# A change to a kernel

A Trainium2 kernel in raw Bass. Each change is traced through the code before it is run; then its result is given, and at the end why.

## The inputs

From the reference program:

~~~python
D_MODEL = 1024
BATCH = 1
SEQ = 256
DEPTH = 2
D_FF = 2816
NORM_EPS = 1e-6
NSA_HEADS = 8
NSA_KV_HEADS = 2
NSA_GROUP = NSA_HEADS // NSA_KV_HEADS
NSA_HEAD_DIM = 64
CMP_BLOCK = 32
CMP_STRIDE = 16
SEL_BLOCK = 64
SEL_TOPK = 16
WINDOW = 512
Q_BLOCK = 128
ROPE_THETA = 10000.0
FORCE_SCORE = 1e4
SSD_HEADS = 16
SSD_HEAD_DIM = 64
SSD_D_INNER = SSD_HEADS * SSD_HEAD_DIM
SSD_GROUPS = 2
SSD_STATE = 128
SSD_CONV = 4
SSD_CHUNK = 128
SSD_NORM_EPS = 1e-5
RWKV_HEAD_DIM = 64
RWKV_HEADS = D_MODEL // RWKV_HEAD_DIM
DECAY_LORA = 64
AAA_LORA = 64
GATE_LORA = 160
RWKV_GN_EPS = 64e-5
N_EVEN = (DEPTH + 1) // 2
N_ODD = DEPTH // 2
NSA_Q_W = NSA_HEADS * NSA_HEAD_DIM
NSA_KV_W = NSA_KV_HEADS * NSA_HEAD_DIM
SSD_XBC = SSD_D_INNER + 2 * SSD_GROUPS * SSD_STATE
IN_SPLITS = (NSA_Q_W, NSA_KV_W, NSA_KV_W, NSA_KV_W, NSA_KV_W, NSA_KV_W, NSA_KV_W,
             NSA_HEADS * 3, SSD_D_INNER, SSD_XBC, SSD_HEADS)
IN_WIDTH = sum(IN_SPLITS)
MIX_OUT_WIDTH = NSA_Q_W + SSD_D_INNER
def setup_inputs(seed=0):
    out = dict(first_inputs(seed))
    for name, value in second_inputs(seed + 1).items():
        if name != "x":
            out[name + "_2"] = value
    return out
def setup_inputs(seed=0):
    import zlib
    import numpy as np
    out = dict(_drawn_inputs(seed))
    spreads = {}
    factors = {'a_cmp_pe_k': 8.0,
     'a_cmp_pe_v': 8.0,
     'c_w1': 8.0,
     'c_w2': 8.0,
     'c_ln_b': 3.984,
     'norm_g_2': 6.185,
     'lam_q2_2': 8.0,
     'subln_g_2': 8.0,
     'final_g_2': 2.672}
    for name, (base, spread) in spreads.items():
        noise = np.random.default_rng([zlib.crc32(name.encode()), seed]).standard_normal(out[name].shape)
        drawn = base * np.exp(spread * noise) if base else spread * noise
        out[name] = __import__('jax').numpy.asarray(drawn.astype(out[name].dtype))
    for name, factor in factors.items():
        out[name] = (out[name] * factor).astype(out[name].dtype)
    return out
~~~

## The kernel

This version passes the check below. Parts that the changes do not touch are left out, as marked.

~~~python
import numpy as np
import concourse.bass as bass
from concourse import mybir
from contextlib import ExitStack
F32 = mybir.dt.float32
ALU = mybir.AluOpType
ACT = mybir.ActivationFunctionType
AX = mybir.AxisListType.X
P = 128
S = 256
T = S // P
D = 1024
KD = D // P
F = 2816
NPAIR = F // (2 * P)
META = 16
# ... lines 17 to 20 left out
NH, NKV = 8, 2
NCMP = (S - 32) // 16 + 1
# ... lines 23 to 29 left out
NROW_A, NROW_B = 124, 104
# ... lines 31 to 89 left out
    def wide(w, c0, n=256):
# ... lines 91 to 100 left out
    for layer in range(2):
# ... lines 102 to 146 left out
    for layer in range(2):
# ... lines 148 to 154 left out
def model_kernel(nc, d, out, stop=None):
    ctx = ExitStack()
    with ctx:
# ... lines 158 to 164 left out
        hT = sb("hT", [P, KD, L2])
        gains = sb("gains", [P, 12, D])
        cst = sb("cst", [P, NCONST])
        colA = sb("colA", [P, NROW_A])
        colB = sb("colB", [P, NROW_B])
        small = sb("small", [P, 512])
        arena = sb("arena", [P, 18656])
        more = sb("more", [P, 2048])
        ps = ctx.enter_context(nc.psum_tensor("ps", [P, 8, 512], F32))
        def const(name, rows=P):
            o, n = CONST[name]
            return cst[0:rows, o:o + n]
        ident, ones = const("ident"), const("ones")
# ... lines 178 to 188 left out
        slot_used = sem("slot_used")
# ... lines 190 to 216 left out
        def dlink(dve, ins):
            ins.then_inc(dve_step, 1)
            dve.wait_ge(dve_step, dve_link())
# ... lines 220 to 222 left out
        def group(o, pairs, frees=0):
            for i, (l, r) in enumerate(pairs):
                last = nc.tensor.matmul(o, l, r, start=(i == 0), stop=(i == len(pairs) - 1))
                if i == 0 and frees:
                    last.then_inc(slot_used, int(frees))
            return last
# ... lines 229 to 232 left out
        def slot8(n, w=256):
            return ring[:, n % NSLOT, 0:KD * w].rearrange("p (k n) -> p k n", k=KD)
# ... lines 235 to 238 left out
        def load_slot(sp, n):
            if n >= NSLOT:
                sp.wait_ge(slot_used, n - NSLOT + 1)
# ... lines 242 to 253 left out
        x_new, x_rooted, xn_done, h_raw, h_lo, h_hi = sem("x_new"), sem("x_rooted"), sem("xn_done"), sem("h_raw"), sem("h_lo"), sem("h_hi")
# ... lines 255 to 257 left out
        pe_h, pe_x, pe_m = Turn(), Turn(), Turn()
        eps1, eps4 = const("eps")[:, 0:1], const("eps")[:, 3:4]
# ... lines 260 to 265 stand in the diff
            if n > 1:
                need_h(pe, n - 1)
            for k in range(KD):
                m = nc.tensor.transpose(ps[:, b + k // 4, (k % 4) * P:(k % 4 + 1) * P], xn[:, t, k * P:(k + 1) * P], ident)
                if k % 4 == 3:
                    m.then_inc(h_raw, 1)
        def trans_meta_pe(pe):
            pe.wait_ge(xm_done, pe_m())
            for k in range(KD):
                m = nc.tensor.transpose(ps[:, 4, 384 + k * META:384 + (k + 1) * META], XMN[:, k * P:(k + 1) * P], ident[0:META, 0:META])
            m.then_inc(hm_raw, 1)
        def h_cols(t):
            return slice(META + t * P, META + (t + 1) * P)
        def h_out_dve(dve, t, col, b=6):
            dve.wait_ge(h_raw, 2 * dve_h() - 1)
            nc.vector.tensor_tensor(hT[:, 0:4, h_cols(t)], ps[:, b, :].rearrange("p (k n) -> p k n", k=4),
                                    col[:, 0:4].rearrange("p (k o) -> p k o", o=1).broadcast_to([P, 4, P]), ALU.mult).then_inc(h_lo, 1)
        def h_out_act(act, t, col, b=6):
# ... lines 284 to 286 left out
            m.then_inc(h_hi, 1)
        def meta_out_dve(dve, col):
            dve.wait_ge(hm_raw, dve_m.n)
            nc.vector.tensor_tensor(hT[:, :, 0:META], ps[:, 4, 384:384 + KD * META].rearrange("p (k n) -> p k n", k=KD),
                                    col.rearrange("p (k o) -> p k o", o=1).broadcast_to([P, KD, META]), ALU.mult).then_inc(h_meta, 1)
        def x_norm_act(act, t, first=False):
# ... lines 293 to 295 left out
            nc.scalar.activation(x_ss[:, t:t + 1], x_ss[:, t:t + 1], ACT.Sqrt, scale=1.0 / D, bias=eps1).then_inc(x_rooted, 1)
# ... lines 297 to 300 left out
        def meta_norm_act(act, new):
# ... lines 302 to 304 left out
            nc.scalar.activation(m_ss, m_ss, ACT.Sqrt, scale=1.0 / D, bias=eps1[0:META]).then_inc(m_rooted, 1)
# ... lines 306 to 313 left out
        def y_root_act(act, t, i, post):
            act.wait_ge(y_bias_in, act_b())
            nc.scalar.activation(y_root[:, t:t + 1], y_ss[:, 2 * t + i:2 * t + i + 1], ACT.Sqrt, scale=y_scale(post),
                                 bias=y_bias[:, t:t + 1]).then_inc(y_rooted, 1)
# ... lines 318 to 405 left out
        def product_pe(pe, s0, nk, lag, lhs, meta=False, ready=lambda k: None, amid=lambda: None, final=False, ahead=0, banks=lambda: None):
# ... lines 407 to 413 left out
            def meta_rows():
                for k in range(nk):
                    for g in range(4):
# ... lines 417 to 419 left out
                        if k == 2 and g == 0:
                            m.then_inc(slot_used, 1)
# ... lines 422 to 428 left out
            for k in range(nk - lag):
# ... lines 430 to 434 left out
                if k % 2 == 1 and not (meta and k == 1):
                    m.then_inc(slot_used, 1)
            for t in tiles:
# ... lines 438 to 445 left out
                for k in range(nk - lag, nk):
# ... lines 447 to 453 left out
                    if t == T - 1 and k % 2 == 1 and k < nk - 1:
                        m.then_inc(slot_used, 1)
                m.then_inc(y_done, 1)
            pe.drain().then_inc(slot_used, 1)
# ... lines 458 to 480 left out
        def ffn_pe(pe, call, between):
            s0, c0 = at[("ffn", call)], NPAIR * call
            def product(o, left, right):
                for k in range(4):
                    m = nc.tensor.matmul(o, left[:, k, :], right[:, k, :], start=(k == 0), stop=(k == 3))
                    if k == 0:
                        first = m
                return first, m
            def direct(t):
                for w in range(2):
# ... lines 491 to 496 stand in the diff
                                m.then_inc(slot_used, 1)
                    if t == 1:
                        m.then_inc(gu_done, 1)
            def raw_first(q):
# ... lines 501 to 504 left out
                for w in range(2):
                    take_slot(pe, n + w)
                    first, m = product(gu_a[:, w, 0], w_part(n + w, 0, 0), h_part(0, 0))
                    if w == 0 and q > 1:
                        first.then_inc(slot_used, 1)
# ... lines 510 to 516 left out
            def mixed_first(q):
                n, u = s0 + 2 * q, 10 * call + q - 1
                gu_a, gu_b = gu_banks(q)
                for i, v in ((1, 0), (2, 1), (3, 2)):
                    pe.wait_ge(h_sums, 4 * call + i)
                    for w in range(2):
                        pe.wait_ge(w_sums, 8 * u + 2 * v + w + 1)
                        left = (w_diff[q % 2][w][:, 0], w_part(n + w, 1, 0), w_diff[q % 2][w][:, 1])[v]
                        first, m = product(gu_a[:, w, i], left, h_diff[:, v])
                        if q == 1 and i == 1 and w == 0:
                            first.then_inc(slot_used, 1)
                m.then_inc(gu_half, 1)
            def mixed_second(q):
# ... lines 530 to 532 left out
                for w in range(2):
                    pe.wait_ge(w_sums, 8 * u + 7 + w)
                    first, m = product(gu_b[:, w, 1], w_diff[q % 2][w][:, 2], h_part(1, 1))
                    if w == 1:
                        first.then_inc(slot_used, 1)
                    first, m = product(gu_b[:, w, 2], w_part(n + w, 1, 1), h_diff[:, 3])
# ... lines 539 to 543 left out
                               5: (4, b[:, 0, 512:1024]), 6: (5, d_p[:, 1]), 7: (1, d_p[:, 0])}[i]
                return nc.tensor.matmul(ps[:, BANK[i], :], hid[p][:, left, :], right, start=(p == 0), stop=(p == LAST))
            def down_ready(p):
# ... lines 547 to 560 stand in the diff
            pe.wait_ge(hidden, c0 + 1)
            for q in range(2, NPAIR):
                raw_first(q)
# ... lines 564 to 566 left out
            for p in range(LATE):
# ... lines 568 to 570 left out
                for i in (7, 4, 6, 5, 1, 2, 3):
# ... lines 572 to 576 left out
                    if i == 7:
                        m.then_inc(slot_used, 1)
            for i in ORDER:
                for p in range(LATE, NPAIR):
# ... lines 581 to 585 left out
                    if (i == 1 and p == LATE) or (i == 3 and p < LAST) or (i == 6 and p == LATE):
                        m.then_inc(slot_used, 1)
                m.then_inc(dn_done, 1)
        def ffn_act(act, call, post_col, meta, b1=6):
            c0 = NPAIR * call
            act.wait_ge(gu_done, 2 * c0 + 1)
            nc.scalar.activation(gate_s, ps[:, 4, :], ACT.Silu).then_inc(silu_done, 1)
            for q in range(1, NPAIR):
# ... lines 594 to 596 left out
                act.wait_ge(hidden, c0 + q)
                nc.scalar.activation(gu_e[:, :, 1:6:4], gu_a[:, :, 0:2], ACT.Copy).then_inc(a_copied, 1)
# ... lines 599 to 604 left out
            nc.scalar.activation(e1, ps[:, BANK[1], :], ACT.Copy).then_inc(e_copied, 1)
            act.wait_ge(dn_done, 7 * call + DONE[5])
            nc.scalar.activation(e5, ps[:, BANK[5], :], ACT.Copy).then_inc(e_copied, 1)
# ... lines 608 to 632 left out
        def down_sums(dve, call, p):
# ... lines 634 to 637 left out
            if p >= 5:
                dve.wait_ge(slot_used, n - 4)
# ... lines 640 to 645 left out
        def ffn_dve(dve, call, post_col, gain, meta, b1=6, early=lambda dve, part: None):
            c0 = NPAIR * call
# ... lines 648 to 810 left out
        def prep_dve(dve):
            dve.wait_ge(row_t, 1)
            nc.vector.tensor_copy(colA[:, 0:8], ps[:, 7, 0:8]).then_inc(col_in, 1)
# ... lines 814 to 833 left out
        gates = gsm[:, 80:128].rearrange("p (t h c) -> p t h c", t=T, c=3)
        cmx = gsm[:, 128:144]
# ... lines 836 to 842 left out
        XP = 3 + S
        xpad = arena[:, 5888:5888 + 4 * XP].rearrange("p (i n) -> p i n", i=4)
        cmE = arena[:, 16300:18348].rearrange("p (q h n) -> p q h n", q=4, h=4)
        xc = arena[:, 6924:9996].rearrange("p (i n) -> p i n", i=12)
# ... lines 847 to 851 left out
        pcmp = arena[:, 11180:11692].rearrange("p (t h n) -> p t h n", t=T, h=NH)
        zsig = arena[:, 11180:11692].rearrange("p (b n) -> p b n", b=2)
        pcT = arena[:, 11692:12204].rearrange("p (t g n) -> p t g n", t=T, g=2)
        prob = arena[:, 12204:15276].rearrange("p (b g c n) -> p b g c n", b=3, g=2, c=2)
        probT = arena[:, 15276:16300]
        seg = arena[:, 12204:16300].rearrange("p (q h t n) -> p q h t n", q=4, h=4, t=T)
        ssd_rows = nc.dram_tensor("ssd_rows", (SH, S), F32, kind="Internal").ap()
        xsig = arena[:, 16300:16812].rearrange("p (b n) -> p b n", b=2)
# ... lines 860 to 866 left out
        mf_ready, mf_taken, m_zero, m_roped = sem("mf_ready"), sem("mf_taken"), sem("m_zero"), sem("m_roped")
        blk_ready, cid_ready, cid_done = sem("blk_ready"), sem("cid_ready"), sem("cid_done")
        pc_in, pc_exp, pc_done, pct_ready, pct_done = sem("pc_in"), sem("pc_exp"), sem("pc_done"), sem("pct_ready"), sem("pct_done")
        gate_done, dt_in, dt_log, dA_ready, dec_in, dec_done = (sem("gate_done"), sem("dt_in"), sem("dt_log"), sem("dA_ready"),
                                                                 sem("dec_in"), sem("dec_done"))
        conv_done, conv_sig, xc_ready, z_sig, z_ready = sem("conv_done"), sem("conv_sig"), sem("xc_ready"), sem("z_sig"), sem("z_ready")
        mx_ready, mx_taken, xdd_ready = sem("mx_ready"), sem("mx_taken"), sem("xdd_ready")
        seg_in, seg_exp, seg_out, cme_exp = sem("seg_in"), sem("seg_exp"), sem("seg_out"), sem("cme_exp")
# ... lines 875 to 877 left out
        TILES = EARLY + [("xbc", i) for i in range(12)] + [("z", i) for i in range(8)]
        TURN = {f: n + 1 for n, f in enumerate(TILES)}
# ... lines 880 to 883 left out
        JOBS = {7: [("cum",)],
# ... lines 885 to 887 left out
                16: [("y", 0), ("y", 1)],
                17: [("y", 2), ("y", 3)],
# ... lines 890 to 910 stand in the diff
        def m_bank(n):
            return ps[:, (2 if n in (3, 4) else 4) + n % 2, :]
        def byhead(a):
            return a.rearrange("p (h n) -> p h n", n=64)
        def perhead(a):
            return a.rearrange("p (h o) -> p h o", o=1).broadcast_to([a.shape[0], a.shape[1], 64])
        def mixer_pe(pe):
            s = at["mixer"]
            hk = lambda k: hT[:, k, META:]
            n0 = pe_u.n
            pe_u.n += len(UNITS)
            def tile_turn(f):
                if TURN[f] > 4:
                    pe.wait_ge(mf_taken, TURN[f] - 2)
# ... lines 925 to 932 stand in the diff
                    m = group(b[:, t * width:(t + 1) * width],
                              [(hT[:, k, META + t * P:META + (t + 1) * P], w[:, k, c0:c0 + width]) for k in range(KD)], frees and t == 0)
                m.then_inc(mf_ready, 1)
# ... lines 936 to 940 left out
            def rotate(r):
                if r == "kv":
                    pe.wait_ge(mf_taken, TURN["kv", 1])
                    m = group(turn_d()[0:64, :], [(const("rot", 64)[:, 0:64], kv[0:64, :, :])])
                else:
# ... lines 946 to 958 stand in the diff
                s += frees
                if frees and e >= 4:
                    take_slot(pe, s)
                if f[0] in ("vs", "vw"):
                    token_tile(f, slot8(s), P, P, frees)
# ... lines 964 to 970 stand in the diff
                    rotate(ROT[e])
            s += 1
# ... lines 973 to 975 left out
            for l in range(32):
                for hs in (slice(0, 64), slice(64, P)):
                    m = nc.tensor.matmul(ps[hs, 6, 0:30], w1[hs, l, :], blk[hs, l, :, :], start=(l == 0), stop=(l == 31),
                                         skip_group_check=True)
                    if l == 0 and hs.start == 0:
                        m.then_inc(slot_used, 1)
            m.then_inc(cid_ready, 1)
            s += 1
            for p in range(STEPS):
# ... lines 985 to 990 left out
                if p == STEPS - 1:
                    pe.drain().then_inc(slot_used, 1)
                if p == 1:
                    pe.wait_ge(cid_done, 1)
                    group(turn_d()[:, 0:30], [(w2k, cid[0:64, :, 0:NCMP])]).then_inc(to_dve, 1)
# ... lines 996 to 1018 left out
                if 0 <= u < len(UNITS):
# ... lines 1020 to 1023 left out
                    for c in range(2):
                        for g in range(2):
                            gs = slice(g * 64, g * 64 + 64)
# ... lines 1027 to 1039 stand in the diff
                    n = n0 + u + 1
                    pe.wait_ge(pt_copied, n)
                    if u == 0:
                        pe.wait_ge(pct_done, 1)
# ... lines 1044 to 1046 left out
                    for c, k in parts:
                        for g in range(2):
                            gs = slice(g * 64, g * 64 + 64)
                            col = ((2 * g + (c or 0)) * (t + 1) + k) * P
                            left, right = (vband[:, j, gs], pcT[:, t, g, :]) if c is None else (vtok[:, k, c, gs], probT[:, col:col + P])
# ... lines 1052 to 1055 left out
                if 0 <= u < len(UNITS):
# ... lines 1057 to 1061 left out
                    for g in range(2):
                        for c in range(2):
                            for k in range(t + 1):
                                col = ((2 * g + c) * (t + 1) + k) * P
# ... lines 1066 to 1071 stand in the diff
                for job in JOBS.get(p, []):
                    x_job_pe(pe, job)
            pe.wait_ge(o_taken, n0 + len(UNITS))
            pe.wait_ge(pt_copied, n0 + len(UNITS))
            def ready(k):
                if k == 4:
                    x_job_pe(pe, ("norm", 1))
                if k >= 4:
                    pe.wait_ge(mb_ready, k - 3)
            product_pe(pe, at["mixer_out"], 12, 6, lambda k, t: (mA[:, k] if k < 4 else mB[:, k - 4])[:, t * P:(t + 1) * P], ready=ready,
                       amid=lambda: trans_pe(pe, 0), ahead=4, banks=lambda: pe.wait_ge(mx_taken, len(XJOB)))
        def x_job_pe(pe, job):
            kind = job[0]
            if kind == "norm":
# ... lines 1086 to 1090 left out
                group(ps[:, 6, 0:S], [(ones, zr[:, 4 * g + i, :]) for i in range(4)]).then_inc(nm_ready, 1)
# ... lines 1092 to 1102 left out
            elif kind == "xT":
                t, q = job[1:]
                pe.wait_ge(xc_ready, 4 * q + 4)
                for i in range(4):
                    m = nc.tensor.transpose(b[:, i * P:(i + 1) * P], xc[:, 4 * q + i, t * P:(t + 1) * P], ident)
            elif kind == "btok":
                pe.wait_ge(xc_ready, 12)
# ... lines 1110 to 1135 left out
        def mixer_act(act):
            n0 = act_u.n
            act_u.n += len(UNITS)
            def tile_in(f):
                act.wait_ge(mf_ready, TURN[f])
# ... lines 1141 to 1159 left out
            nc.scalar.activation(cid[:, :, 0:NCMP], ps[:, 6, 0:30].rearrange("p (h n) -> p h n", h=2), ACT.Silu).then_inc(cid_done, 1)
            nc.scalar.preload_act_table_set(LN_EXP)
            act.wait_ge(mf_taken, TURN["gl", 0])
            gv = gates[:, :, :, :].rearrange("p t h c -> p t (h c)")
            alink(act, nc.scalar.activation(gv, glog[:, :, 0:24], ACT.Exp, scale=-1.0))
            sigmoid_of(gv).then_inc(gate_done, 1)
            nc.scalar.activation(nega, a_log, ACT.Exp)
            for p in range(STEPS):
                f = TILES[len(EARLY) + p]
                b = tile_in(f)
                if f[0] == "xbc":
# ... lines 1171 to 1176 stand in the diff
                    if i >= 2:
                        act.wait_ge(z_ready, i - 1)
                    nc.scalar.activation(zr[:, i, :], b, ACT.Copy)
                    nc.scalar.activation(zsig[:, i % 2, :], b, ACT.Exp, scale=-1.0).then_inc(mf_taken, 1)
                    act.wait_ge(mf_taken, TURN[f])
                    sigmoid_of(zsig[:, i % 2, :]).then_inc(z_sig, 1)
                if p == 0:
                    act.wait_ge(dt_in, 1)
                    alink(act, nc.scalar.activation(sp_b, sp_a, ACT.Abs))
                    alink(act, nc.scalar.activation(sp_b, sp_b, ACT.Exp, scale=-1.0))
                    nc.scalar.activation(sp_b, sp_b, ACT.Ln, bias=1.0).then_inc(dt_log, 1)
# ... lines 1188 to 1196 stand in the diff
                    act.wait_ge(pt_ready, n)
                    if u > 0:
# ... lines 1199 to 1204 stand in the diff
                    act.wait_ge(sc_masked, n)
                    for g in range(2):
                        for c in range(2):
                            m = nc.scalar.activation(prob[:, n % 3, g, c, 0:w], prob[:, n % 3, g, c, 0:w], ACT.Exp,
                                                     bias=astat[:, n % 3, 2 * g + c:2 * g + c + 1],
                                                     accum_out=astat[:, n % 3, 4 + 2 * g + c:5 + 2 * g + c])
                    m.then_inc(exp_done, 1)
                if 1 <= p <= 12:
                    i = p - 1
                    act.wait_ge(conv_done, i + 1)
                    if i >= 2:
                        act.wait_ge(xc_ready, i - 1)
                    alink(act, nc.scalar.activation(xsig[:, i % 2, :], xc[:, i, :], ACT.Exp, scale=-1.0))
                    sigmoid_of(xsig[:, i % 2, :]).then_inc(conv_sig, 1)
                for job in ACT_JOBS.get(p, []):
                    x_job_act(act, job)
            x_job_act(act, ("norm", 1))
        def x_job_act(act, job):
            if job[0] == "cum":
                act.wait_ge(dec_in, 1)
                nc.scalar.activation(dec, dec, ACT.Exp).then_inc(dec_done, 1)
# ... lines 1226 to 1231 stand in the diff
                act.wait_ge(seg_in, q + 1)
                for t in range(T):
                    for h in range(4):
                        m = nc.scalar.activation(seg[:, q, h, t, :], seg[:, q, h, t, :], ACT.Exp, bias=nacs[:, t, 4 * q + h:4 * q + h + 1])
                    m.then_inc(seg_exp, 1)
            elif job[0] == "y":
# ... lines 1238 to 1240 left out
            elif job[0] == "norm":
# ... lines 1242 to 1244 left out
                nc.scalar.activation(xc[:, 4 * g, :], xc[:, 4 * g, :], ACT.Exp, scale=-0.5).then_inc(nm_done, 1)
        def mixer_dve(dve):
# ... lines 1247 to 1275 left out
            dve.wait_ge(mf_taken, TURN["gl", 0])
# ... lines 1277 to 1279 left out
            def x_job(job):
# ... lines 1281 to 1286 left out
                if kind == "seg":
                    q = job[1]
                    for t in range(T):
                        dve.wait_ge(seg_exp, 2 * q + t + 1)
# ... lines 1291 to 1297 stand in the diff
                    return
                if kind == "norm":
                    g = job[1]
                    dve.wait_ge(nm_done, g + 1)
                    for i in range(4 * g, 4 * g + 4):
                        nc.vector.scalar_tensor_tensor(mB[:, i, :], mB[:, i, :], colA[:, 108 + i:109 + i], xc[:, 4 * g, :],
# ... lines 1304 to 1335 left out
            for p in range(STEPS):
                f = TILES[len(EARLY) + p]
                u = p - U0
                if 0 <= u < len(UNITS):
# ... lines 1340 to 1344 left out
                    pr = prob[:, n % 3, :, :, 0:w]
                    msk = qmask[:, L2 - w:].rearrange("p (a b n) -> p a b n", a=1, b=1).broadcast_to([P, 2, 2, w])
# ... lines 1347 to 1360 stand in the diff
                    nc.vector.tensor_copy(kcmp, next_d()[:, 0:30]).then_inc(dve_out, 1)
                    b = next_d()
# ... lines 1363 to 1372 left out
                if p == 2:
                    dve.wait_ge(m_zero, 2)
                    madd = const("cmpadd").rearrange("p (t o n) -> p t o n", t=T, o=1).broadcast_to([P, T, 4, NCMP])
                    for g in range(2):
                        m = nc.vector.tensor_tensor(pcmp[:, :, 4 * g:4 * g + 4, 0:NCMP],
                                                    next_d()[:, 0:8 * NCMP].rearrange("p (t h n) -> p t h n", t=T, h=4), madd, ALU.add)
                        m.then_inc(dve_out, 1)
                    dve.wait_ge(dve_out, dve_d.n)
                    pv = pcmp[:, :, :, 0:NCMP]
# ... lines 1382 to 1410 stand in the diff
                    n, w = n0 + u + 1, (t + 1) * P
                    rec = astat[:, n % 3, 8:12]
                    rec2 = rec.rearrange("p (g c) -> p g c", g=2)
                    pr = prob[:, n % 3, :, :, 0:w]
                    dve.wait_ge(exp_done, n)
                    dlink(dve, nc.vector.reciprocal(rec, astat[:, n % 3, 4:8]))
                    if u == 0:
                        dve.wait_ge(gate_done, 1)
                    dlink(dve, nc.vector.tensor_tensor(rec2, rec2, gates[:, t, j::4, 1:3], ALU.mult))
                    nc.vector.tensor_tensor(pr, pr, rec.rearrange("p (g c o) -> p g c o", g=2, o=1).broadcast_to([P, 2, 2, w]), ALU.mult)\
# ... lines 1421 to 1424 left out
        def mixer_pool(pool):
            pool.wait_ge(xn_done, 4)
            nc.gpsimd.memset(xpad[:, :, 0:3], 0.0).then_inc(m_zero, 1)
            pool.wait_ge(m_zero, 1)
            nc.gpsimd.memset(pcmp[:, :, :, :].rearrange("p t h n -> p (t h n)"), 0.0).then_inc(m_zero, 1)
# ... lines 1430 to 1436 left out
            for q in range(4):
                if q == 0:
                    pool.wait_ge(pt_ready, len(UNITS))
                elif q == 3:
                    pool.wait_ge(o_ready, len(UNITS))
                nc.gpsimd.dma_start(seg[:, q].rearrange("p h t n -> p h (t n)"),
# ... lines 1443 to 1449 stand in the diff
        def grow(i):
            return gains[:, i:i + 2, :].rearrange("p a (k n) -> p (a k) n", n=S)
# ... lines 1452 to 1504 left out
        def rwkv_pe(pe):
# ... lines 1506 to 1518 left out
            def norm_product(j):
                pe.wait_ge(act_out, job["k", j])
                n = turn_d("ss", j)
                group(bank_d(n)[:, 0:S], [(const("blockones"), w_c[:, j, :])]).then_inc(to_dve, 1)
# ... lines 1523 to 1537 left out
            first = [turn_a("k", j) for j in range(4)]
# ... lines 1539 to 2212 left out
        FT = [(kind, i) for a in "df" for half in range(2) for kind in (a + "q", a + "k", a + "v") for i in (2 * half, 2 * half + 1)]
        FT += [(kind, i) for kind in ("dz", "fz") for i in range(4)]
        FT[1], FT[2] = FT[2], FT[1]
        FT[7], FT[8] = FT[8], FT[7]
        QK = {"dq": 0, "dk": 4, "fq": 8, "fk": 12}
        POS = {ft: p for p, ft in enumerate(FT)}
        f_ready, f_taken, x_ready, x_taken = sem("f_ready"), sem("f_taken"), sem("x_ready"), sem("x_taken")
# ... lines 2220 to 2226 left out
        def f_bank(layer, n):
            i = n - 36 * layer
            return ps[:, (i - 1 if layer == 0 else i - 3) if i in (3, 4) else 4 + n % 2, :]
# ... lines 2230 to 2253 left out
        def hybrid_pe(pe, layer):
# ... lines 2255 to 2258 left out
            raw_n, v_n = {}, {}
# ... lines 2260 to 2269 left out
            need_h(pe, pe_h.n)
            pe.wait_ge(h_meta, layer + 1)
            for p in range(4):
                if p < 2:
                    take_slot(pe, s + p)
                raw_n[FT[p]] = n = f_turn()
                fc = slice(f_cols(layer, FT[p][0]).start, META + P)
# ... lines 2277 to 2287 stand in the diff
                slot, half = (s + p % 2, (p - 6) // 2) if paired else (s, p % 2)
                if p in (6, 7) or (p % 2 == 0 and not paired):
                    take_slot(pe, slot)
                raw_n[FT[p]] = n = f_turn()
                fc = f_cols(layer, FT[p][0])
                group(f_bank(layer, n)[:, fc], [(slot8(slot)[:, k, half * P:(half + 1) * P], hT[:, k, fc]) for k in range(KD)],
                      frees={4: 2, 8: 0, 9: 1, 10: 2}.get(p, 1 - p % 2)).then_inc(f_ready, 1)
                if p == 9:
                    s += 3
                elif p % 2 == 1 and not paired:
                    s += 1
                if p == len(FT) - 1:
                    pe.drain().then_inc(slot_used, 1)
# ... lines 2301 to 2309 left out
                if kind in ("dv", "fv"):
                    pe.wait_ge(f_taken, raw_n[kind, i])
# ... lines 2312 to 2315 left out
                if p in steps:
# ... lines 2317 to 2323 left out
                    else:
                        pe.wait_ge(f_taken, raw_n["fk", i])
# ... lines 2326 to 2359 left out
                if p - 1 in norms:
# ... lines 2361 to 2363 left out
                    group(f_bank(layer, n)[:, lo:L2], [(ones, hsq[:, h % 2, lo:])]).then_inc(f_ready, 1)
            pe.wait_ge(f_taken, pe_f.n)
            product_pe(pe, at[("hybrid_out", layer)], KD, 5, lambda k, t: hmT[:, k, q_cols(t)], meta=layer == 0,
                       ready=lambda k: pe.wait_ge(hm_ready, KD * layer + k + 1), amid=lambda: between_pe(pe, layer == 0, layer == 0),
                       final=layer == 1)
        def hybrid_act(act, layer):
# ... lines 2370 to 2373 left out
            for p in range(len(FT)):
# ... lines 2375 to 2377 left out
                fc = f_cols(layer, kind)
# ... lines 2379 to 2405 left out
                if p in steps:
# ... lines 2407 to 2410 left out
                    for c in range(2):
                        m = nc.scalar.activation(prob_of(layer, n)[0:r, c, 0:w], prob_of(layer, n)[0:r, c, 0:w], ACT.Exp,
                                                 bias=hstat[0:r, b, c:c + 1], accum_out=hstat[0:r, b, 2 + c:3 + c])
# ... lines 2414 to 2422 left out
        def hybrid_dve(dve, layer):
# ... lines 2424 to 2434 left out
            for p in range(len(FT)):
# ... lines 2436 to 2450 left out
                if p in steps:
# ... lines 2452 to 2460 left out
                    if kind == "d":
                        bias = q_mask(t).rearrange("p (o n) -> p o n", o=1).broadcast_to([r, 2, w])
                    else:
                        if i == 0:
                            dve.wait_ge(bias_ready, dve_b())
                        bias = bias_of(t)[:, 2 * i:2 * i + 2, :]
                    dlink(dve, nc.vector.tensor_tensor(pr, ps[0:r, 0:2, 0:w], bias, ALU.add))
                    nc.vector.tensor_reduce(hstat[0:r, b, 0:2], pr, AX, ALU.max, negate=True).then_inc(sc_masked, 1)
                if p in rot_steps:
                    kind, i = FT[rot_steps[p]]
                    fc = f_cols(layer, kind)
# ... lines 2472 to 2521 left out
        def hybrid_pool(pool, layer):
# ... lines 2523 to 2527 left out
            for p in ROT_TILES:
                kind, i = FT[p]
                fc = f_cols(layer, kind)
# ... lines 2531 to 2654 left out
~~~

## The check

Each version is built for the chip and then run in the instruction-level simulator with its race detector on. The run must end, and the outputs must be finite and agree with the reference within bounds. A version can fail by a data race, a semaphore race, a deadlock, NaN or inf, wrong values, a read of memory that it has not written, or a refusal by the build. The simulator fills memory that was never written with NaN and refuses most reads of bytes that still belong to an earlier tile.

## Change 1, to the kernel above

~~~diff
--- before.py
+++ after.py
@@ -260,6 +260,11 @@
         def need_h(eng, n):
             eng.wait_ge(h_lo, n)
             eng.wait_ge(h_hi, n)
+        def need_part(pe, k):
+            if k == 0:
+                pe.wait_ge(h_lo, pe_h.n)
+            elif k == 4:
+                pe.wait_ge(h_hi, pe_h.n)
         def trans_pe(pe, t, b=6):
             n = pe_h()
             pe.wait_ge(xn_done, n)
@@ -491,6 +496,8 @@
                     take_slot(pe, s0 + w)
                     for i in range(2):
                         for k in range(KD):
+                            if w == 0 and i == 0:
+                                need_part(pe, k)
                             m = nc.tensor.matmul(ps[:, 4 + w, 256 * i + P * t:256 * i + P * (t + 1)], slot8(s0 + w)[:, k, i * P:(i + 1) * P],
                                                  hT[:, k, h_cols(t)], start=(k == 0), stop=(k == KD - 1))
                             if t == 1 and w == 1 and i == 0 and k == 0:
@@ -547,14 +554,12 @@
                 take_slot(pe, s0 + 2 * NPAIR + p)
                 pe.wait_ge(hid_sums, 4 * (c0 + p) + 4)
                 pe.wait_ge(d_sums, 4 * (c0 + p) + 4)
-            need_h(pe, pe_h.n)
             direct(0)
             if call > 0:
                 pe.wait_ge(x_new, {1: 4, 2: 6, 3: 10}[call])
             raw_first(1)
             trans_pe(pe, 1)
             raw_second(1)
-            need_h(pe, pe_h.n)
             direct(1)
             mixed_first(1)
             mixed_second(1)
@@ -890,21 +895,23 @@
                 18: [("y", 4), ("y", 5), ("norm", 0)],
                 19: [("y", 6), ("y", 7)]}
         ACT_JOBS = {7: [("cum",)],
-                    14: [("cme", 0), ("cme", 1)],
-                    15: [("seg", 0), ("cme", 2)],
-                    16: [("seg", 1), ("y", 0), ("y", 1), ("cme", 3)],
-                    17: [("seg", 2), ("y", 2), ("y", 3)],
-                    18: [("seg", 3), ("y", 4), ("y", 5), ("norm", 0)],
+                    13: [("cme", 1), ("cme", 2), ("cme", 0)],
+                    14: [("seg", 0), ("cme", 3), ("seg", 1)],
+                    15: [("seg", 2)],
+                    16: [("y", 0), ("y", 1), ("seg", 3)],
+                    17: [("y", 2), ("y", 3)],
+                    18: [("y", 4), ("y", 5), ("norm", 0)],
                     19: [("y", 6), ("y", 7)]}
         DVE_JOBS = {7: [("cum",)],
                     12: [("z", 0), ("xT", 0, 0), ("xT", 0, 1)],
                     13: [("z", 1), ("xT", 1, 0), ("xT", 1, 1), ("btok",)],
                     14: [("z", 2), ("cb",), ("st", 0), ("st", 1)],
-                    15: [("z", 3), ("seg", 0)],
-                    16: [("y", 0), ("y", 1), ("z", 4), ("seg", 1)],
-                    17: [("y", 2), ("y", 3), ("z", 5), ("seg", 2)],
-                    18: [("y", 4), ("y", 5), ("z", 6), ("seg", 3)],
+                    15: [("seg", 0), ("z", 3), ("seg", 1)],
+                    16: [("y", 0), ("y", 1), ("z", 4), ("seg", 2)],
+                    17: [("y", 2), ("y", 3), ("z", 5), ("seg", 3)],
+                    18: [("y", 4), ("y", 5), ("z", 6)],
                     19: [("norm", 0), ("y", 6), ("z", 7), ("y", 7)]}
+        CME = {q: n + 1 for n, q in enumerate((1, 2, 0, 3))}
         XJOB = {j: n + 1 for n, j in enumerate(j for p in sorted(JOBS) for j in JOBS[p] if j[0] != "norm")}
         def x_bank(n):
             return ps[:, (1, 7, 0)[n % 3], :]
@@ -925,8 +932,17 @@
                 return m_bank(TURN[f])
             def feature_tile(f, w, c0, frees=False):
                 group(tile_turn(f)[:, 0:S], [(w[:, k, c0:c0 + P], hk(k)) for k in range(KD)], frees).then_inc(mf_ready, 1)
-            def half_tile(f, w, c0, t, frees=False):
-                return group(m_bank(TURN[f])[:, t * P:(t + 1) * P], [(w[:, k, c0:c0 + P], hT[:, k, h_cols(t)]) for k in range(KD)], frees)
+            def half_tile(f, w, c0, t, frees=False, first=False, amid=lambda: None):
+                for k in range(KD):
+                    if first:
+                        need_part(pe, k)
+                    if k == 4:
+                        amid()
+                    m = nc.tensor.matmul(m_bank(TURN[f])[:, t * P:(t + 1) * P], w[:, k, c0:c0 + P], hT[:, k, h_cols(t)],
+                                         start=(k == 0), stop=(k == KD - 1))
+                    if k == 0 and frees:
+                        m.then_inc(slot_used, 1)
+                return m
             def token_tile(f, w, c0, width, frees=False):
                 b = tile_turn(f)
                 for t in range(T):
@@ -946,13 +962,10 @@
                     pe.wait_ge(mf_taken, TURN[("q", r) if r < 4 else (("ks", "kw")[r - 4], 0)])
                     m = group(turn_d()[:, 0:S], [(const("rot"), fm[:, r, :])])
                 m.then_inc(to_dve, 1)
-            need_h(pe, pe_h.n)
             for e, f in enumerate(EARLY[0:4]):
                 if e % 2 == 0:
                     take_slot(pe, s + e // 2)
-                half_tile(f, slot8(s + e // 2), f[1] % 2 * P, 0)
-            trans_pe(pe, 1)
-            need_h(pe, pe_h.n)
+                half_tile(f, slot8(s + e // 2), f[1] % 2 * P, 0, first=e == 0, amid=(lambda: trans_pe(pe, 1)) if e == 3 else lambda: None)
             done = {1, 3, 5, 7, 9, 10}
             for e, f in enumerate(EARLY):
                 frees = e - 1 in done
@@ -964,7 +977,7 @@
                 elif f[0] == "gl":
                     token_tile(f, slot8(s), 0, 40, frees)
                 elif e < 4:
-                    half_tile(f, slot8(s), f[1] % 2 * P, 1, frees).then_inc(mf_ready, 1)
+                    half_tile(f, slot8(s), f[1] % 2 * P, 1, frees, first=e == 0).then_inc(mf_ready, 1)
                 else:
                     feature_tile(f, slot8(s), f[1] % 2 * P, frees)
                 if e in ROT:
@@ -1027,13 +1040,6 @@
                             m = nc.tensor.matmul(ps[:, g, c * 256:c * 256 + w], fm[gs, j, t * P:(t + 1) * P], fm[gs, 4 + c, 0:w],
                                                  start=True, stop=True, skip_group_check=True)
                     m.then_inc(sc_ready, 1)
-                if p == 5:
-                    pe.wait_ge(pc_done, 1)
-                    for t in range(T):
-                        for g in range(2):
-                            m = nc.tensor.transpose(ps[:, 7, (2 * t + g) * P:(2 * t + g + 1) * P],
-                                                    pcmp[:, t, 4 * g:4 * g + 4, :].rearrange("p h n -> p (h n)"), ident)
-                    m.then_inc(pct_ready, 1)
                 u = p - U0 - 3
                 if 0 <= u < len(UNITS):
                     t, j = UNITS[u]
@@ -1066,6 +1072,13 @@
                                 m = nc.tensor.transpose(ps[:, 2 + col // 512, col % 512:col % 512 + P],
                                                         prob[:, n % 3, g, c, k * P:(k + 1) * P], ident)
                     m.then_inc(pt_ready, 1)
+                if p == 5:
+                    pe.wait_ge(pc_done, 1)
+                    for t in range(T):
+                        for g in range(2):
+                            m = nc.tensor.transpose(ps[:, 7, (2 * t + g) * P:(2 * t + g + 1) * P],
+                                                    pcmp[:, t, 4 * g:4 * g + 4, :].rearrange("p h n -> p (h n)"), ident)
+                    m.then_inc(pct_ready, 1)
                 if p == 12:
                     pe.wait_ge(sc_masked, n0 + len(UNITS))
                     pe.wait_ge(pct_done, 1)
@@ -1171,6 +1184,7 @@
                     if p >= 4:
                         act.wait_ge(conv_done, p - 3)
                     act.wait_ge(m_zero, 1)
+                    nc.scalar.activation(xc[:, p, :], b, ACT.Identity, scale=colA[:, 84 + p:85 + p], bias=colA[:, 96 + p:97 + p])
                     nc.scalar.activation(xpad[:, p % 4, 3:XP], b, ACT.Copy).then_inc(mf_taken, 1)
                 else:
                     i = f[1]
@@ -1188,9 +1202,6 @@
                 if p == 3:
                     act.wait_ge(pc_in, 1)
                     nc.scalar.activation(pcmp[:, :, :, 0:NCMP], pcmp[:, :, :, 0:NCMP], ACT.Exp).then_inc(pc_exp, 1)
-                if p == 5:
-                    act.wait_ge(pct_ready, 1)
-                    nc.scalar.activation(pcT[:, :, :, :].rearrange("p t g n -> p (t g n)"), ps[:, 7, :], ACT.Copy).then_inc(pct_done, 1)
                 u = p - U0 - 2
                 if 0 <= u < len(UNITS):
                     n, cols = n0 + u + 1, 512 * (UNITS[u][0] + 1)
@@ -1199,6 +1210,9 @@
                         act.wait_ge(o_ready, n - 1)
                     nc.scalar.activation(probT[:, 0:cols], ps[:, 2:4, :].rearrange("p a n -> p (a n)")[:, 0:cols], ACT.Copy)\
                         .then_inc(pt_copied, 1)
+                if p == 5:
+                    act.wait_ge(pct_ready, 1)
+                    nc.scalar.activation(pcT[:, :, :, :].rearrange("p t g n -> p (t g n)"), ps[:, 7, :], ACT.Copy).then_inc(pct_done, 1)
                 u = p - U0
                 if 0 <= u < len(UNITS):
                     n, w = n0 + u + 1, (UNITS[u][0] + 1) * P
@@ -1226,6 +1240,8 @@
             elif job[0] == "cme":
                 q = job[1]
                 act.wait_ge(raw_in[q], 16)
+                if q == 0:
+                    act.wait_ge(xc_ready, 12)
                 nc.scalar.activation(cmE[:, q, :, :], seg[:, q, :, 1, :], ACT.Exp).then_inc(cme_exp, 1)
             elif job[0] == "seg":
                 q = job[1]
@@ -1291,7 +1307,7 @@
                         s4 = seg[:, q, :, t, :]
                         nc.vector.tensor_tensor(s4, s4, cb[:, 2 * t + q // 2, :].rearrange("p (o n) -> p o n", o=1).broadcast_to([P, 4, P]),
                                                 ALU.mult).then_inc(seg_out, 1)
-                    dve.wait_ge(cme_exp, q + 1)
+                    dve.wait_ge(cme_exp, CME[q])
                     e = cmE[:, q, :, :]
                     nc.vector.tensor_tensor(e, e, xc[:, 10 + q // 2, P:S].rearrange("p (o n) -> p o n", o=1).broadcast_to([P, 4, P]),
                                             ALU.mult).then_inc(seg_out, 1)
@@ -1347,14 +1363,30 @@
                     dlink(dve, nc.vector.tensor_tensor(pr, ps[:, 0:2, :].rearrange("p g (c n) -> p g c n", c=2)[:, :, :, 0:w], msk, ALU.add))
                     nc.vector.tensor_reduce(astat[:, n % 3, 0:4].rearrange("p (g c) -> p g c", g=2), pr, AX, ALU.max,
                                             negate=True).then_inc(sc_masked, 1)
+                if 2 <= p <= 13:
+                    i = p - 2
+                    dve.wait_ge(conv_sig, i + 1)
+                    nc.vector.tensor_tensor(xc[:, i, :], xc[:, i, :], xsig[:, i % 2, :], ALU.mult).then_inc(xc_ready, 1)
+                if p == 4:
+                    dve.wait_ge(pc_exp, 1)
+                    dve.wait_ge(gate_done, 1)
+                    pv = pcmp[:, :, :, 0:NCMP]
+                    mul = const("cmpmul").rearrange("p (t o n) -> p t o n", t=T, o=1).broadcast_to([P, T, NH, NCMP])
+                    over = cmx.rearrange("p (t h o) -> p t h o", t=T, o=1).broadcast_to([P, T, NH, NCMP])
+                    cm2 = cmx.rearrange("p (t h) -> p t h", t=T)
+                    dlink(dve, nc.vector.tensor_tensor(pv, pv, mul, ALU.mult))
+                    dlink(dve, nc.vector.tensor_reduce(cm2, pv, AX, ALU.add))
+                    dlink(dve, nc.vector.tensor_scalar(cmx, cmx, 1e-30, None, ALU.max))
+                    dlink(dve, nc.vector.reciprocal(cmx, cmx))
+                    dlink(dve, nc.vector.tensor_tensor(cm2, cm2, gates[:, :, :, 0], ALU.mult))
+                    nc.vector.tensor_tensor(pv, pv, over, ALU.mult).then_inc(pc_done, 1)
                 if f[0] == "xbc":
                     dve.wait_ge(mf_taken, TURN[f])
                     dve.wait_ge(m_zero, 1)
                     cw = lambda c: colA[:, 48 + 12 * c + p:49 + 12 * c + p]
-                    dlink(dve, nc.vector.tensor_scalar(xc[:, p, :], xpad[:, p % 4, 0:S], cw(0), colA[:, 96 + p:97 + p], ALU.mult, ALU.add))
-                    for c in range(1, 4):
+                    for c in range(3):
                         m = nc.vector.scalar_tensor_tensor(xc[:, p, :], xpad[:, p % 4, c:c + S], cw(c), xc[:, p, :], ALU.mult, ALU.add)
-                        if c < 3:
+                        if c < 2:
                             dlink(dve, m)
                     m.then_inc(conv_done, 1)
                 if p == 1:
@@ -1382,29 +1414,12 @@
                     over = cmx.rearrange("p (t h o) -> p t h o", t=T, o=1).broadcast_to([P, T, NH, NCMP])
                     dlink(dve, nc.vector.tensor_reduce(cmx.rearrange("p (t h) -> p t h", t=T), pv, AX, ALU.max))
                     nc.vector.tensor_tensor(pv, pv, over, ALU.subtract).then_inc(pc_in, 1)
-                if p == 4:
-                    dve.wait_ge(pc_exp, 1)
-                    dve.wait_ge(gate_done, 1)
-                    pv = pcmp[:, :, :, 0:NCMP]
-                    mul = const("cmpmul").rearrange("p (t o n) -> p t o n", t=T, o=1).broadcast_to([P, T, NH, NCMP])
-                    over = cmx.rearrange("p (t h o) -> p t h o", t=T, o=1).broadcast_to([P, T, NH, NCMP])
-                    cm2 = cmx.rearrange("p (t h) -> p t h", t=T)
-                    dlink(dve, nc.vector.tensor_tensor(pv, pv, mul, ALU.mult))
-                    dlink(dve, nc.vector.tensor_reduce(cm2, pv, AX, ALU.add))
-                    dlink(dve, nc.vector.tensor_scalar(cmx, cmx, 1e-30, None, ALU.max))
-                    dlink(dve, nc.vector.reciprocal(cmx, cmx))
-                    dlink(dve, nc.vector.tensor_tensor(cm2, cm2, gates[:, :, :, 0], ALU.mult))
-                    nc.vector.tensor_tensor(pv, pv, over, ALU.mult).then_inc(pc_done, 1)
                 u = p - U0 - 3
                 if 0 <= u < len(UNITS):
                     t, j = UNITS[u]
                     n = n0 + u + 1
                     dve.wait_ge(o_ready, n)
                     nc.vector.tensor_copy(mA[:, j, t * P:(t + 1) * P], ps[:, 6, 0:P]).then_inc(o_taken, 1)
-                if 1 <= p <= 12:
-                    i = p - 1
-                    dve.wait_ge(conv_sig, i + 1)
-                    nc.vector.tensor_tensor(xc[:, i, :], xc[:, i, :], xsig[:, i % 2, :], ALU.mult).then_inc(xc_ready, 1)
                 u = p - U0
                 if 0 <= u < len(UNITS):
                     t, j = UNITS[u]
@@ -1443,7 +1458,7 @@
                                     ssd_rows[4 * q:4 * q + 4, :].rearrange("(o h) n -> o h n", o=1).broadcast_to([P, 4, S])).then_inc(raw_in[q], 16)
             mask = const("segmask").rearrange("p (a b n) -> p a b n", a=1, b=1).broadcast_to([P, 4, T, P])
             for q in range(4):
-                pool.wait_ge(cme_exp, q + 1)
+                pool.wait_ge(cme_exp, CME[q])
                 nc.gpsimd.tensor_tensor(seg[:, q], seg[:, q], mask, ALU.add).then_inc(seg_in, 1)
         def wide8(o):
             return arena[:, o:o + 2048].rearrange("p (k n) -> p k n", k=KD)
@@ -2277,11 +2292,14 @@
                 group(f_bank(layer, n)[:, fc], [(slot8(s + p % 2)[:, k, (p // 2) * P:(p // 2 + 1) * P], hT[:, k, fc]) for k in range(KD)])
                 if p == 2 - layer:
                     trans_pe(pe, 1)
-            need_h(pe, pe_h.n)
             for p in range(4):
                 fc = slice(META + P, L2)
-                group(f_bank(layer, raw_n[FT[p]])[:, fc],
-                      [(slot8(s + p % 2)[:, k, (p // 2) * P:(p // 2 + 1) * P], hT[:, k, fc]) for k in range(KD)]).then_inc(f_ready, 1)
+                for k in range(KD):
+                    if p == 0:
+                        need_part(pe, k)
+                    m = nc.tensor.matmul(f_bank(layer, raw_n[FT[p]])[:, fc], slot8(s + p % 2)[:, k, (p // 2) * P:(p // 2 + 1) * P],
+                                         hT[:, k, fc], start=(k == 0), stop=(k == KD - 1))
+                m.then_inc(f_ready, 1)
             s += 2
             for p in range(4, len(FT)):
                 paired = 6 <= p <= 9
~~~

### Trace

1. The hunks in order.
- `need_part`: new helper that waits on `h_lo` at k=0 and on `h_hi` at k=4.
- `direct`: two `need_h` calls become `need_part` in the w=0, i=0 group.
- `ACT_JOBS`, `DVE_JOBS`, `CME`: the cme jobs run in order 1, 2, 0, 3 and earlier; seg jobs move.
- `half_tile`: an open loop with `first` and `amid`; `trans_pe(pe, 1)` moves inside the e=3 group.
- PE and ACT at p=5: the pct transposes and their copy (bank 7, `pcT`) move below the unit work.
- ACT: a new Identity write of `xc[:, p]`; DVE now runs three taps instead of four.
- cme 0 waits for `xc_ready` 12; DVE and Pool wait on `CME[q]`.
- DVE: the sigmoid product moves from i=p-1 to i=p-2; the p=4 block moves up.
- Hybrid: second-half products use `need_part`.

2. `need_part`. `h_out_dve` writes `hT[:, 0:4, ...]` and increments `h_lo`. `h_out_act` increments `h_hi`, for the upper four k by the symmetry of the names; its body is left out. Products with k=0..3 read the low half and k=4..7 the high half, so each read follows its wait. After the first group both counts have been reached, so later groups need nothing. `pe_h.n` is read when the line is emitted: in `direct(1)` it is read after `trans_pe(pe, 1)` has stepped it. Closed.

3. Does the weaker wait let PE write a bank still being read? The transposes shown use the default b=6, banks 6 and 7, while `direct` writes 4 and 5 and `half_tile` e=0 writes `m_bank(1)` = bank 5. ACT still reading bank 7 for `h_hi` does not collide. Meta columns are in bank 4, but their reader is DVE (`meta_out_dve`), whose progress `h_hi` never signalled. Earlier ACT reads for tile 0 precede the root that the normalised tile needs, hence precede `h_lo`. What ACT reads for tile 1 between those points is in left-out lines; nothing printed puts it in bank 4 or 5.

4. `half_tile` with `amid`. At e=3, k=4, an accumulation is open in `m_bank(4)` = bank 2. The transposes write banks 6 and 7. The Trainium skill's PSUM page says that a first matmul clears bits only in its own bank and quadrants, so bank 2's partial sum survives. `trans_pe` waits for `xn_done` n and `need_h` n-1; the latter was reached at e=0. The upstream work needs no result of e=3, since `mf_ready` is incremented only in the second loop. In that loop e=0 uses the stepped count. `frees` is a bool, and the increment of one sits at k=0 as in `group`. The last matmul is returned for `mf_ready`. Closed.

5. New Identity write. Tap 3 read `xpad[:, p % 4, 3:3+S]`, which is `b`, with `colA[:, 48+36+p]` = column 84+p. The bias is column 96+p. The new op computes exactly `b*w3 + bias`; DVE adds c=0, 1, 2. Scale and bias are [P,1] operands and the source is fp32 PSUM, all legal for ScalarE. The ScalarE page counts identity among the functions in every table set.
Does DVE see it? `mf_taken` is incremented by the following Copy on ACT, a strict FIFO, and DVE waits `mf_taken, TURN[f]`.
Does ACT see `colA`? The columns read here are filled by DVE in `columns_dve`, before the DVE `h_lo` that PE waited on before `mf_ready`.
Is the `xc` memory free? ACT has waited for PE's tile, `m_zero` from Pool, and the cid result. Each p has its own 256 columns. Closed.

6. Loops over the conv.
- p=0: ACT writes xc 0, DVE taps give `conv_done` 1.
- p=1: ACT waits `conv_done` 1 and gives `conv_sig` 1.
- p=2: DVE waits `conv_sig` 1 and gives `xc_ready` 1.
- p=7: ACT i=6 waits `xc_ready` 5 (index 4, DVE p=6) and `conv_done` 7 (DVE p=6). DVE i=5 waits `conv_sig` 6 (ACT p=6).
- p=12: ACT i=11 waits `xc_ready` 10 (DVE p=11).
- p=13: DVE i=11 gives `xc_ready` 12.
Each of these waits points to an earlier step. `xsig` alternates: writing i waits for the product of i-2. `xT` needs at most `xc_ready` 8, and 11 exist by DVE p=12. `btok` needs 12, given at p=13 above the DVE jobs. Closed.

7. p=4 and p=5. DVE p=2 gives `pc_in`, ACT p=3 gives `pc_exp`, and DVE p=4 waits for it, with conv 4 not needed. PE p=5 then waits for `pc_done`.
Could the moved pct sit behind its own consumer? The o block at u=0 waits `pct_done`, at p=U0+3. If U0 were 2, PE would block before its own transposes. The value of U0 is left out. The job steps do not determine it: `sc_masked` for all eight units at p=12 allows several values. With U0=3 the o block starts at p=6, pt at p=5, and ACT's copy order (pt, then pct) matches PE's order. This remains a named risk with no printed line against the change.

8. The cme jobs. `cmE[:, 0]` is 16300:16812, exactly `xsig`. Writing it waits `xc_ready` 12, after the last `xsig` read, so that overlap closes. q=1..3 occupy 16812:18348; no printed view overlaps them.
With U0=3, `pt_ready` 8 comes at PE p=12 and `o_ready` 8 at PE p=13. `raw_in[0..2]` can then be met at ACT p=13 and `raw_in[3]` at p=14. PE reaches these before its jobs of the same step. The ACT copies they need precede ACT's jobs too.
`CME` = {1:1, 2:2, 0:3, 3:4} matches the emission order. Pool q=0 waits 3, q=1 waits 1, q=2 waits 2, q=3 waits 4; each guarantees the read of `seg[:, q]` by its cme.

9. The seg jobs. ACT p=14: seg 0 needs `seg_in` 1, from Pool after cme count 3. cme 3 sits before seg 1, and seg 1 needs only `seg_in` 2. `seg_exp` keeps order 0 to 3.
DVE p=15: seg 0 waits `seg_exp` 1 and 2, z 3 waits on ACT p=15, seg 1 waits on ACT p=14. DVE p=16: seg 2 from ACT p=15. DVE p=17: seg 3 from ACT p=16, behind y 0 and y 1. The y 0 job at step 16 needs seg 0, from DVE p=15. No cycle. `seg_out` keeps its order, so counts on it hold.
DVE reads `cb` in seg 0 straight after `st` instead of after z 3. Is a link lost? z 3 waits on an ACT increment made without knowledge of `cb`, so moving it past seg 0 removes no visible order. `xc[:, 10]` is ordered by `CME[0]` after `xc_ready` 12. Closed.

10. Hybrid. p=0 of the second loop waits h_lo then h_hi with the stepped count; p=1..3 follow. start/stop match `group`, and `f_ready` stays on the last matmul. Closed.

11. Weighing. Each shown counter and operand closes. The riskiest new access is the early `cmE[:, 0]` write over `xsig`, closed by `act.wait_ge(xc_ready, 12)`. The leftover doubts are the hidden U0 (a deadlock) and unseen occupants of the arena tail (a race). The forecast is a pass.

Verdict before the run: it passes the check (chance of passing: 79 in 100).

### Result

The version passed the check. It also gave the right result on a Trainium2 chip.

## Why change 1 passed

A near version failed with a data race:

~~~text
RaceCondition: Single-core race (core 0)
WRITE(arena) without proper synchronization with prior op READ(arena) which is DVE instruction #378, but this WRITE is only synchronized with DVE instructions through #377.
Prior Instruction I-10636 : DVE TensorTensor wait:S[conv_sig]>=11 out=[dt.float32@arena_set+9484:[[18656, 128], [1, 256]]] in=[dt.float32@arena_set+9484:[[18656, 128], [1, 256]], dt.float32@arena_set+16300:[[18656, 128], [1, 256]]] op=AluOpType.mult  update:S[xc_ready]++1
[cut]
~~~

From that version to this one:

~~~diff
--- before.py
+++ after.py
@@ -896,5 +896,5 @@
                 19: [("y", 6), ("y", 7)]}
         ACT_JOBS = {7: [("cum",)],
-                    13: [("cme", 0), ("cme", 1), ("cme", 2)],
+                    13: [("cme", 1), ("cme", 2), ("cme", 0)],
                     14: [("seg", 0), ("cme", 3), ("seg", 1)],
                     15: [("seg", 2)],
@@ -912,4 +912,5 @@
                     18: [("y", 4), ("y", 5), ("z", 6)],
                     19: [("norm", 0), ("y", 6), ("z", 7), ("y", 7)]}
+        CME = {q: n + 1 for n, q in enumerate((1, 2, 0, 3))}
         XJOB = {j: n + 1 for n, j in enumerate(j for p in sorted(JOBS) for j in JOBS[p] if j[0] != "norm")}
         def x_bank(n):
@@ -1240,4 +1241,6 @@
                 q = job[1]
                 act.wait_ge(raw_in[q], 16)
+                if q == 0:
+                    act.wait_ge(xc_ready, 12)
                 nc.scalar.activation(cmE[:, q, :, :], seg[:, q, :, 1, :], ACT.Exp).then_inc(cme_exp, 1)
             elif job[0] == "seg":
@@ -1305,5 +1308,5 @@
                         nc.vector.tensor_tensor(s4, s4, cb[:, 2 * t + q // 2, :].rearrange("p (o n) -> p o n", o=1).broadcast_to([P, 4, P]),
                                                 ALU.mult).then_inc(seg_out, 1)
-                    dve.wait_ge(cme_exp, q + 1)
+                    dve.wait_ge(cme_exp, CME[q])
                     e = cmE[:, q, :, :]
                     nc.vector.tensor_tensor(e, e, xc[:, 10 + q // 2, P:S].rearrange("p (o n) -> p o n", o=1).broadcast_to([P, 4, P]),
@@ -1456,5 +1459,5 @@
             mask = const("segmask").rearrange("p (a b n) -> p a b n", a=1, b=1).broadcast_to([P, 4, T, P])
             for q in range(4):
-                pool.wait_ge(cme_exp, q + 1)
+                pool.wait_ge(cme_exp, CME[q])
                 nc.gpsimd.tensor_tensor(seg[:, q], seg[:, q], mask, ALU.add).then_inc(seg_in, 1)
         def wide8(o):
~~~

The easiest place to break was `cmE[:, 0]`. It covers arena 16300:16812, exactly `xsig`, and its job now runs at ACT p=13, while DVE's sigmoid products run one step later (`i = p - 2`). The line that keeps it right is `if q == 0: act.wait_ge(xc_ready, 12)`: count 12 comes from the product of i=11, the last reader of `xsig`.

The near version ran `("cme", 0)` first at 13 and waited only for `raw_in[0]`. Its message names DVE's read at `arena_set+16300`, with `xc` at 9484 = 6924 + 10·256, so i=10, in buffer 10 % 2 = 0. ACT's last wait on the products was `xc_ready` 10 (i=11), which covers index 9 only. That leaves i=10 and i=11 open. The message cuts the writer, likely the `cme` 0 Exp.

The reorder to 1, 2, 0 puts that wait after two cme jobs that need none. Because `cme_exp` counts no longer equal q + 1, DVE and Pool use `CME[q]`. The wait cannot hang: `xc_ready` 12 stands above DVE's p=13 jobs and needs only `conv_sig` 12 from ACT p=12.

In the passing kernel `cme` 0 stood at 14, likely covered there by `z_ready` 1, after the i=11 product. The rule, that a write must be ordered after the last read, is shown by the message and the code.

The trace in hindsight. The forecast was right. Step 8 decided it: it found the overlap of `cmE[:, 0]` with `xsig` and closed it with the added wait; step 6 supplied the counts. Steps 3, 5, 7 and 9 rested in part on left-out lines: ACT's reads between tiles, the filling of `colA` 84 and 96, `U0` and the length of `UNITS`, and the bodies of the z, cb and y jobs. The result settles the two open doubts: no deadlock arises from the moved pct block, and no unseen view of the arena tail races.

To carry over. When a job that overwrites a shared arena range moves earlier and the range's reader moves later, recount which reader index the writer's waits really reach. If jobs counted by one semaphore are reordered, recompute every wait that assumed the old order.
